# A change to a kernel

A Trainium2 kernel in raw Bass. Each change is traced through the code before it is run; then its result is given, and at the end why.

## The inputs

From the reference program:

~~~python
D_MODEL = 1024
BATCH = 1
SEQ = 1024
DEPTH = 2
A_HEADS = 4
A_QK_DIM = 64
A_V_DIM = 2 * A_QK_DIM
A_QK_COLS = A_HEADS * 2 * A_QK_DIM
A_WIDTH = A_HEADS * A_V_DIM
ROPE_THETA = 500000.0
ROPE_DIM = A_QK_DIM // 4
Q_BLOCK = 128
NEG_INF = -1e30
C_WIDTH = 512
CONV_WIDTH = 3
R_HEADS = 4
R_QK_DIM = 64
R_V_DIM = 2 * R_QK_DIM
R_QK_COLS = R_HEADS * R_QK_DIM
R_WIDTH = R_HEADS * R_V_DIM
R_CHUNK = 128
RET_THETA = 10000.0
N_BRANCH = 3
BRANCH_WIDTH = 512
EPS = 1e-6
SPLIT_SIZES = (A_QK_COLS, A_QK_COLS, A_WIDTH, A_WIDTH,
               C_WIDTH, C_WIDTH, C_WIDTH, C_WIDTH,
               R_QK_COLS, R_QK_COLS, R_WIDTH, R_WIDTH,
               N_BRANCH * D_MODEL)
IN_COLS = sum(SPLIT_SIZES)
D_MIX = D_MODEL
CONV_WIDTH_2 = D_MIX // 4
CONV_GROUPS = 4
CONV_K = 31
MLA_HEADS = 8
MLA_NOPE = 64
MLA_ROPE = 32
MLA_QK = MLA_NOPE + MLA_ROPE
MLA_V = 64
MLA_WIDTH = MLA_HEADS * MLA_V
Q_LORA = 768
KV_LORA = 256
ROPE_THETA_2 = 10000.0
SG_HEADS = 4
SG_CHUNK = 128
def setup_inputs(seed=0):
    out = dict(first_inputs(seed))
    for name, value in second_inputs(seed + 1).items():
        if name != "x":
            out[name + "_2"] = value
    return out
def setup_inputs(seed=0):
    import zlib
    import numpy as np
    out = dict(_drawn_inputs(seed))
    spreads = {}
    factors = {'attn_subln_g': 8.0,
     'final_norm_g': 3.452,
     'conv_b_2': 4.823,
     'conv_ln_g_2': 35.232,
     'conv_ln_b_2': 64.0,
     'conv_pw_b_2': 45.36,
     'q_norm_g_2': 4.593,
     'qk_q_g_2': 5.279,
     'qk_k_g_2': 4.459,
     'sg_ln_g_2': 64.0,
     'sg_ln_b_2': 200.0,
     'sg_b_2': 6.468,
     'branch_norm_g_2': 5.282}
    for name, (base, spread) in spreads.items():
        noise = np.random.default_rng([zlib.crc32(name.encode()), seed]).standard_normal(out[name].shape)
        drawn = base * np.exp(spread * noise) if base else spread * noise
        out[name] = __import__('jax').numpy.asarray(drawn.astype(out[name].dtype))
    for name, factor in factors.items():
        out[name] = (out[name] * factor).astype(out[name].dtype)
    return out
~~~

## The kernel

This version passes the check below. Parts that the changes do not touch are left out, as marked.

~~~python
from contextlib import ExitStack
import numpy as np
import concourse.bass as bass
from concourse import mybir
F32 = mybir.dt.float32
F32R = mybir.dt.float32r
BF16 = mybir.dt.bfloat16
ALU = mybir.AluOpType
ACT = mybir.ActivationFunctionType
AX_X = mybir.AxisListType.X
class Group:
    pass
P = 128
SEQ, D_MODEL, DEPTH = 1024, 1024, 2
KT = D_MODEL // P
NT = SEQ // P
HALF = SEQ // 2
EPS = 1e-6
NEG = -1e30
HEADS = 4
# ... lines 21 to 28 left out
B1_PRELUDE = [("q", 0, 0), ("q", 0, 1), ("sq", 0, 0), ("k", 0, 0), ("sq", 0, 1), ("k", 0, 1), ("sk", 0, 0),
              ("sk", 0, 1), ("v", 0, 0), ("v", 0, 1)]
B1_SLOTS = [([("vt", 0, 0)], [("q", 1, 0)]),
# ... lines 32 to 67 left out
def pieces(slots, heads, h, q, after):
    return [(p[0], h + p[1], p[2]) for p in slots[q][after]
            if 0 <= h + p[1] < heads and (len(p) == 3 or p[3] == (h == heads - 1))]
def all_pieces(prelude, slots, heads):
    out = list(prelude)
    for h in range(heads):
        for q in range(NT):
            out += pieces(slots, heads, h, q, 0) + pieces(slots, heads, h, q, 1)
    return out
def panels_of_block1():
    out = []
    for kind, h, half in all_pieces(B1_PRELUDE, B1_SLOTS, HEADS):
        if kind in ("q", "k", "v", "z") and half == 0:
# ... lines 81 to 85 left out
    for pr in range(HEADS // 2):
# ... lines 87 to 111 left out
    for kind, p, sd, half in all_pair_pieces():
        if kind in ("q", "kv"):
# ... lines 114 to 116 left out
def runs(panels):
    out, off = [], 0
    for p in range(0, len(panels), 2):
# ... lines 120 to 122 left out
        else:
            out.append([p, 1, sizes, off])
        off += sum(sizes)
    return out, off
def uses_of_block1():
    a = [("s", h, q, c) for h in range(HEADS) for q in range(NT) for c in (0, 1)]
# ... lines 129 to 145 left out
    a += [("cq", 0), ("cq", 1), ("cq", 2), ("cq", 3), ("pw", 0), ("pw", 1), ("zm", 0), ("zm", 1), ("sg", 0), ("sg", 1)]
    a += [("cq", 4), ("cq", 5), ("ckv", 0), ("ckv", 1), ("zm", 2), ("zm", 3)]
    t = ["cmean", "smean", "cvar", "svar", "cbn", ("vst", 0), ("vst", 1), "wgt", "sbn", "cqs", "kr", "ckvs",
         "krswap", "mbn"]
    a += [("s", p, i) for p in range(PAIRS) for i in range(STEPS)]
    return a, t
def uses_of_pairs():
# ... lines 153 to 169 stand in the diff
    def buf(self, use):
        return self.at[use] % self.buffers
    def filled(self, L, use, j=0):
# ... lines 173 to 186 stand in the diff
    def upto(self, L, k):
        return self.sem, L * self.per + k + self.before
class Chain:
    def __init__(self, sem, per_layer, base=0):
        self.sem, self.per, self.k, self.L, self.base = sem, per_layer, 0, 0, base
    def step(self, eng, ins):
        ins.then_inc(self.sem, 1)
        self.k += 1
        eng.wait_ge(self.sem, self.L * self.per + self.k + self.base)
    def layer(self, L):
        self.k, self.L = 0, L
# ... lines 198 to 237 left out
def build(nc, per1, per2, x, w1, par1, lamv, finalg, w2, par2, pww, sgw, sgb, consts, ropes, out, xs):
    counts = {}
    with ExitStack() as top:
        def sem(name):
            return top.enter_context(nc.semaphore(name))
        def sb(name, shape, dt=F32):
            return top.enter_context(nc.sbuf_tensor(name, shape, dt))
        X = sb("X", [P, KT, SEQ])
# ... lines 246 to 257 left out
        psA = top.enter_context(nc.psum_tensor("psA", [P, 2, SEQ], F32))
        psT = top.enter_context(nc.psum_tensor("psT", [P, 2, SEQ], F32))
# ... lines 260 to 264 left out
        env.maskb, env.rope, env.epsc, env.psA, env.psT = maskb, rope, epsc, psA, psT
# ... lines 266 to 270 left out
def three_pass_half(pe, dst, whi, wlo, rhi, rlo, nk, M, half, begun, arrived=None):
# ... lines 272 to 283 left out
def three_pass(pe, ps, whi, wlo, rhi, rlo, nk, M, begun, first=True, last=True, arrived=None,
# ... lines 285 to 287 left out
    for k in order:
        if arrived is not None:
            arrived(k)
        cols = slice(k * M, (k + 1) * M)
        for w, r, end in ((whi, rhi, False), (whi, rlo, False), (wlo, rhi, True)):
            for h in (0, 1):
                mm = pe.matmul(dst[h], w[:, cols], r[k][:, h * HALF:(h + 1) * HALF],
# ... lines 295 to 332 left out
def first_block(env, per, counts):
    nc, X, Hhi, Hlo, rope, ident, ones = env.nc, env.X, env.Hhi, env.Hlo, env.rope, env.ident, env.ones
    psA, psT, identb, maskb, epsc = env.psA, env.psT, env.identb, env.maskb, env.epsc
    SCALE = A_QK ** -0.5
    with ExitStack() as ctx:
        def sem(name):
            return ctx.enter_context(nc.semaphore("b1_" + name))
        def sb(name, shape, dt=F32):
            return ctx.enter_context(nc.sbuf_tensor("b1_" + name, shape, dt))
# ... lines 342 to 354 left out
        swapr = sb("swapr", [P, P])
        rtab = sb("rtab", [P, K.n - K.dmask])
        rowmax = sb("rowmax", [P, 2])
        negmax = sb("negmax", [P, 2, 2])
        rowsum = sb("rowsum", [P, 2, 2])
        inv = sb("inv", [P, 2, 2])
        credit = sb("credit", [P, 2])
# ... lines 362 to 372 stand in the diff
        s.w_loaded = [sem("w_loaded0"), sem("w_loaded1")]
        consts_in, params_in, mask_in = sem("consts_in"), sem("params_in"), sem("mask_in")
        x_in = [sem("x_in0"), sem("x_in1")]
        x_turned, setup = sem("x_turned"), sem("setup")
        rope_in = Tally(sem("rope_in"), 2 * 16)
        x_ready = Tally(sem("x_ready"), KT)
        out_filled = Tally(sem("out_filled"), KT)
# ... lines 380 to 385 left out
        rotated = Tally(sem("rotated"), 4 * HEADS)
        nmax = Tally(sem("nmax"), HEADS * NT)
        mixed = Tally(sem("mixed"), HEADS * NT)
        a_sq, a_rs, a_out = (Tally(sem(n), 2 * HEADS) for n in ("a_sq", "a_rs", "a_out"))
        b_hi, b_lo = (Tally(sem(n), 2 * HEADS + 2 * B1_TILES) for n in ("b_hi", "b_lo"))
        merged = Tally(sem("merged"), 2 * KT)
        c_out = Tally(sem("c_out"), B1_TILES)
        rk_scaled, r_rot = Tally(sem("rk_scaled"), HEADS // 2), Tally(sem("r_rot"), HEADS)
        r_sq, r_rs, r_out = (Tally(sem(n), HEADS) for n in ("r_sq", "r_rs", "r_out"))
        m_hi, m_lo = Tally(sem("m_hi"), KT), Tally(sem("m_lo"), KT)
        f_sum, f_rs = sem("f_sum"), sem("f_rs")
        dve_step = Chain(sem("dve_step"), per.get("d1", 1), 2)
# ... lines 398 to 400 left out
        WT = X[:, 0:4].rearrange("p a b -> p (a b)").rearrange("p (k q) -> p k q", k=NT)
        PR = [[X[:, 4], X[:, 5]], [X[:, 6], X[:, 7]]]
        TMP, ROT = upad[:, 2:2 + HALF], upad[:, 2 + HALF:]
        SQSUM = wk[:, 7]
        Q, KK, V, R_ROT = wk[:, 0], wk[:, 1], wk[:, 2], wk[:, 7]
        RSQ, R_RAWQ, R_RAWK, R_RAWV = upad[:, 2:], rraw[:, 0], wk[:, 5], rraw[:, 1]
        KZ, SM, KS, ST, QX = wk[:, 4], wk[:, 4], wk[:, 5], wk[:, 6], wk[:, 7]
        DM = rtab[:, 0:HEADS * P].rearrange("p (h c) -> p h c", h=HEADS)
# ... lines 409 to 419 left out
        def head_rows(h):
            return slice((h % 2) * A_QK, (h % 2 + 1) * A_QK)
        def ring_of(use):
            return (A, psA) if use in A.at else (T, psT)
        block = ctx.enter_context(nc.Block())
# ... lines 425 to 439 left out
        def _(pe):
            def panel(L, name, rhi, rlo, nk=KT, j=0, arrived=None):
# ... lines 442 to 446 left out
                else:
                    if A.before(name):
                        pe.wait_ge(*A.room(L, name, j))
                    dst, done = psA[:, A.buf(name)], A.filled_sem
                three_pass(pe, dst, env.Whi[:, p % 2], env.Wlo[:, p % 2], [rhi[:, k] for k in range(nk)],
                           [rlo[:, k] for k in range(nk)], nk, P, s.panel_begun, arrived=arrived).then_inc(done, 1)
            def full(dst, lhsT, rhs, start=True, stop=True):
                for h in (0, 1):
                    c = slice(h * HALF, (h + 1) * HALF)
                    mm = pe.matmul(dst[:, c], lhsT, rhs[:, c], start=start, stop=stop)
                return mm
            def turn(dst, src, blocks):
                for i in range(blocks):
                    mm = pe.transpose(dst[:, i * P:(i + 1) * P], src[:, i * P:(i + 1) * P], ident[:])
                return mm
            def swap(L, use, raw, mat, raw_tile):
                pe.wait_ge(*A.drained(L, raw))
                if T.before(use):
                    pe.wait_ge(*T.room(L, use))
                full(psT[:, T.buf(use)], mat[:], raw_tile).then_inc(T.filled_sem, 1)
            def scores(L, h, q):
                n = (q + 1) * P
                for c in (0, 1):
                    use = ("s", h, q, c)
                    if A.before(use):
                        pe.wait_ge(*A.room(L, use))
                if q == 0:
                    pe.wait_ge(*rotated.upto(L, 4 * h + 4))
                for k0 in range(0, n, HALF):
                    k1 = min(n, k0 + HALF)
                    for c in (0, 1):
                        dst, rows = psA[:, A.buf(("s", h, q, c))], slice(c * A_QK, (c + 1) * A_QK)
                        pe.matmul(dst[:, k0:k1], AQ[h % 2][rows, q * P:n], AK[h % 2][rows, k0:k1], start=True,
                                  stop=k1 < n)
                for c in (0, 1):
                    dst = psA[:, A.buf(("s", h, q, c))]
                    pe.matmul(dst[:, q * P:n], identb[:], maskb[:], start=False, stop=True)\
                        .then_inc(A.filled_sem, 1)
            def piece(L, use):
                def arrived(k):
# ... lines 487 to 496 stand in the diff
                    mm = three_pass_half(pe, psF, env.Whi[:, p % 2], env.Wlo[:, p % 2],
                                         [Hhi[:, k] for k in range(KT)], [Hlo[:, k] for k in range(KT)], KT, P,
                                         half, None if half else s.panel_begun, arrived if use == B1_PRELUDE[0] else None)
                elif kind in ("sq", "sk"):
                    mm = pe.matmul(psF, swapa[:], RAW[:, c], start=True, stop=True)
                elif kind == "vt":
                    mm = turn(psF, RAW[:, c], NT // 2)
                else:
                    pe.wait_ge(*a_sq.upto(L, 2 * h + half + 1))
# ... lines 506 to 513 stand in the diff
                    c0 = max(0, k - 4 * g) * P
                    mm = pe.matmul(psAV[:, c0:], AVAL[h % 2][:, k * P:(k + 1) * P], WT[:, k, c0:],
                                   start=k == 0, stop=k == 4 * g + 3)
                mm.then_inc(AV.filled_sem, 1)
            def attention(L):
                for use in B1_PRELUDE:
                    piece(L, use)
                scores(L, 0, 0)
                for h in range(HEADS):
                    for q in range(NT):
                        if q + 1 < NT:
                            scores(L, h, q + 1)
                        elif h + 1 < HEADS:
                            scores(L, h + 1, 0)
                        for use in pieces(B1_SLOTS, HEADS, h, q, 0):
                            piece(L, use)
                        if q == 4:
# ... lines 531 to 540 stand in the diff
                piece(L, ("ss", HEADS - 1, 1))
            def merge(L, i):
                with pe.Fori(0, KT) as j:
                    panel(L, ("gate", i, 0), Hhi, Hlo, j=j)
                    pe.wait_ge(*b_lo.upto(L, (8, 12)[i]))
                    pe.wait_ge(*b_hi.upto(L, (8, 12)[i]))
                    panel(L, ("branch", i, 0), Bhi, Blo, B1_TILES, j=j)
            def turn_keys(L, pr):
                use = ("ks", pr)
                pe.wait_ge(*rk_scaled.upto(L, pr + 1))
                pe.wait_ge(*T.room(L, use))
                turn(psT[:, T.buf(use)], KZ, NT).then_inc(T.filled_sem, 1)
            def turn_values(L, h):
                use = ("rvt", h)
                pe.wait_ge(*A.drained(L, ("rv", h)))
                pe.wait_ge(*T.room(L, use))
                turn(psT[:, T.buf(use)], R_RAWV, NT).then_inc(T.filled_sem, 1)
            def chunk_scores(L, h):
# ... lines 559 to 561 left out
                pe.wait_ge(*ring.room(L, use))
                for n in range(NT):
                    c = slice(n * P, (n + 1) * P)
                    mm = pe.matmul(ps[:, ring.buf(use), c], KK[rows, c], Q[rows, c], start=True, stop=True)
                mm.then_inc(ring.filled_sem, 1)
            def chunk_states(L, h):
# ... lines 568 to 571 left out
                pe.wait_ge(*T.room(L, use))
                for n in range(NT - 1):
                    mm = pe.matmul(psT[rows, T.buf(use), n * P:(n + 1) * P],
                                   KS[:, n * P + (h % 2) * A_QK:n * P + (h % 2 + 1) * A_QK],
                                   V[:, n * P:(n + 1) * P], start=True, stop=True)
                mm.then_inc(T.filled_sem, 1)
            def chunk_outputs(L, h):
                use, rows = ("ro", h), head_rows(h)
                ring, ps = ring_of(use)
                pe.wait_ge(*ring.room(L, use))
                pe.wait_ge(*ring_of(("rs", h))[0].drained(L, ("rs", h)))
                pe.wait_ge(*T.drained(L, ("kv", h)))
                for n in range(NT):
                    c = slice(n * P, (n + 1) * P)
# ... lines 586 to 588 left out
                mm.then_inc(ring.filled_sem, 1)
            def head_squares(L, h):
                use = ("rss", h)
                pe.wait_ge(*r_sq.upto(L, h + 1))
                pe.wait_ge(*T.room(L, use))
                full(psT[:, T.buf(use)], ones[:], RSQ).then_inc(T.filled_sem, 1)
            pe.wait_ge(consts_in, 64)
            for t in range(NT):
# ... lines 597 to 599 left out
                turn(psA[:, t % 2], wk[:, 2 + t % 2], KT).then_inc(x_turned, 1)
            pe.wait_ge(setup, 1)
            with pe.Fori(0, DEPTH) as L:
                pe.wait_ge(*sq_added.upto(L, KT))
                full(psT[:, 0], ones[:], SQSUM).then_inc(summed.sem, 1)
# ... lines 605 to 665 left out
            full(psT[:, 0], ones[:], SQSUM).then_inc(summed.sem, 1)
        @block.scalar
        def _(act):
            def root(L, use, dst, mean, done, cols=SEQ):
                act.wait_ge(*T.filled(L, use))
                act.activation(dst, psT[:, T.buf(use), 0:cols], ACT.Ln, bias=epsc[:, 0:1], scale=mean)\
                    .then_inc(T.freed(use), 1)
                act.wait_ge(*T.drained(L, use))
                act.activation(dst, dst, ACT.Exp, scale=-0.5).then_inc(done, 1)
            def take(L, use, dst, func=ACT.Copy, j=0):
                act.wait_ge(*A.filled(L, use, j))
                act.activation(dst, psA[:, A.buf(use)], func).then_inc(A.freed(use), 1)
            def exps(L, h, q):
                act.wait_ge(*nmax.upto(L, h * NT + q + 1))
                n = (q + 1) * P
                for c in (0, 1):
                    use = ("s", h, q, c)
                    act.activation(PR[q % 2][c][:, 0:n], psA[:, A.buf(use), 0:n], ACT.Exp,
                                   bias=negmax[:, q % 2, c:c + 1], scale=SCALE,
# ... lines 685 to 691 stand in the diff
                        act.wait_ge(*rotated.upto(L, 4 * h + half + (1 if kind == "k" else 3)))
                    act.activation(RAW[:, c], psF, ACT.Copy).then_inc(F.freed(use), 1)
                elif kind == "z":
                    act.wait_ge(*F.filled(L, use))
                    if h:
                        act.wait_ge(*a_out.upto(L, 2 * h - 1 + half))
                    act.activation(Z[:, c], psF, ACT.Silu).then_inc(F.freed(use), 1)
                    act.preload_act_table_set("natural_log_exp_and_others")
                elif kind == "ss":
                    n = 2 * h + half
                    act.wait_ge(*F.filled(L, use))
                    act.activation(TMP, psF, ACT.Ln, bias=epsc[:, 0:1], scale=1.0 / P).then_inc(F.freed(use), 1)
                    act.wait_ge(*F.drained(L, use))
                    act.activation(TMP, TMP, ACT.Exp, scale=-0.5).then_inc(a_rs.sem, 1)
            def split(L, h, half):
                c = slice(half * HALF, (half + 1) * HALF)
                act.wait_ge(*a_out.upto(L, 2 * h + half + 1))
                act.activation(Bhi[:, h, c], TMP, ACT.Copy).then_inc(b_hi.sem, 1)
            def values(L, h, g):
                act.wait_ge(*AV.filled(L, (h, g)))
                if (h, g) != (0, 0):
                    act.wait_ge(*b_lo.upto(L, 2 * h + g))
                act.activation(TMP, psAV, ACT.Square).then_inc(a_sq.sem, 1)
            def attention(L):
                act.preload_act_table_set("natural_log_exp_and_others")
                for use in B1_PRELUDE:
# ... lines 718 to 720 left out
                for h in range(HEADS):
                    for q in range(NT):
                        if q + 1 < NT:
                            exps(L, h, q + 1)
                        elif h + 1 < HEADS:
                            exps(L, h + 1, 0)
                        for use in late:
                            piece(L, use)
                        for use in pieces(B1_SLOTS, HEADS, h, q, 0):
                            piece(L, use)
                        if q == 4:
# ... lines 732 to 741 stand in the diff
                        for use in pieces(B1_SLOTS, HEADS, h, q, 1):
                            if use[0] == "ss":
                                late.append(use)
                            else:
                                piece(L, use)
                values(L, HEADS - 1, 1)
                piece(L, ("ss", HEADS - 1, 1))
                split(L, HEADS - 1, 1)
            def gates(L, i):
                with act.Fori(0, KT // 2) as jj:
                    for b in (0, 1):
                        use = ("gate", i, b)
                        act.wait_ge(*A.drained(L, ("branch", i, 0), jj * 2 + b - 2))
                        act.wait_ge(*A.filled(L, use, jj * 2))
                        act.activation(wk[:, b], psA[:, A.buf(use)], ACT.Sigmoid).then_inc(A.freed(use), 1)
            def keys(L, pr):
                act.wait_ge(*T.filled(L, ("ks", pr)))
                act.activation(KS, psT[:, T.buf(("ks", pr))], ACT.Copy).then_inc(T.freed(("ks", pr)), 1)
            def head_norm(L, h):
# ... lines 761 to 763 left out
                act.wait_ge(*ring.filled(L, use))
# ... lines 765 to 769 left out
                act.activation(Bhi[:, h], RSQ, ACT.Copy).then_inc(b_hi.sem, 1)
# ... lines 771 to 776 left out
            with act.Fori(0, DEPTH) as L:
# ... lines 778 to 783 left out
                act_step.step(act, act.activation(wk[:, 2], psT[:, 0], ACT.Ln, bias=epsc[:, 0:1],
                                                  scale=1.0 / D_MODEL))
                act.activation(wk[:, 2], wk[:, 2], ACT.Exp, scale=-0.5).then_inc(rstd.sem, 1)
                for j in range(KT):
                    act.wait_ge(*h_scaled.upto(L, j + 1))
                    act.activation(Hhi[:, j], X[:, j], ACT.Copy).then_inc(h_hi.sem, 1)
# ... lines 790 to 793 left out
                act.wait_ge(*rotated.upto(L, 4 * HEADS))
                act.dma_start(rope[:], env.ropes[1]).then_inc(rope_in.sem, 16)
                gates(L, 0)
                for c in range(B1_TILES):
# ... lines 798 to 805 left out
                    act.activation(Bhi[:, c], wk[:, 7], ACT.Copy).then_inc(b_hi.sem, 1)
# ... lines 807 to 829 left out
                for j in range(KT):
                    act.wait_ge(*merged.upto(L, KT + j + 1))
                    act.activation(Hhi[:, j], X[:, j], ACT.Copy).then_inc(m_hi.sem, 1)
# ... lines 833 to 841 left out
            act.activation(wk[:, 2], psT[:, 0], ACT.Ln, bias=epsc[:, 0:1], scale=1.0 / D_MODEL).then_inc(f_sum, 1)
# ... lines 843 to 845 left out
        def _(dve):
            def step(ins):
                dve_step.step(dve, ins)
            def rotate(L, use, raw, raw_tile, dst, done):
                dve.wait_ge(*A.drained(L, raw))
                step(dve.tensor_tensor(dst, raw_tile, rope[:, 0], ALU.mult))
                dve.wait_ge(*T.filled(L, use))
                dve.tensor_tensor(R_ROT, psT[:, T.buf(use)], rope[:, 1], ALU.mult).then_inc(T.freed(use), 1)
                dve.wait_ge(*T.drained(L, use))
                dve.tensor_tensor(dst, dst, R_ROT, ALU.add).then_inc(done, 1)
            def maxima(L, h, q):
                n = (q + 1) * P
                for c in (0, 1):
                    use = ("s", h, q, c)
                    dve.wait_ge(*A.filled(L, use))
                    step(dve.reduce_max(rowmax[:, c:c + 1], psA[:, A.buf(use), 0:n], AX_X))
                dve.tensor_scalar(negmax[:, q % 2], rowmax[:], -SCALE, None, ALU.mult).then_inc(nmax.sem, 1)
            def mix(L, h, q):
                n = (q + 1) * P
                p0, p1 = PR[q % 2][0][:, 0:n], PR[q % 2][1][:, 0:n]
                dve.wait_ge(*A.drained(L, ("s", h, q, 0)))
                dve.wait_ge(*A.drained(L, ("s", h, q, 1)))
                step(dve.reciprocal(inv[:, q % 2], rowsum[:, q % 2]))
                step(dve.tensor_scalar(p1, p1, inv[:, q % 2, 1:2], lam[:, 4:5], ALU.mult, ALU.mult))
                dve.scalar_tensor_tensor(out=p0, in0=p0, scalar=inv[:, q % 2, 0:1], in1=p1, op0=ALU.mult, op1=ALU.add)\
# ... lines 871 to 877 stand in the diff
                    dve.tensor_tensor(ROT, psF, rope[:, 1, c], ALU.mult).then_inc(F.freed(use), 1)
                    step(dve.tensor_tensor(dst, RAW[:, c], rope[:, 0, c], ALU.mult))
                    dve.wait_ge(*F.drained(L, use))
                    dve.tensor_tensor(dst, dst, ROT, ALU.add).then_inc(rotated.sem, 1)
                    dve.wait_ge(*rotated.upto(L, 4 * h + half + (1 if kind == "sq" else 3)))
                elif kind == "vt":
                    dve.wait_ge(*F.filled(L, use))
                    dve.tensor_copy(AVAL[h % 2][:, c], psF).then_inc(F.freed(use), 1)
                elif kind == "ss":
                    n = 2 * h + half
                    dve.wait_ge(*a_rs.upto(L, n + 1))
                    dve.scalar_tensor_tensor(out=TMP, in0=psAV, scalar=gcol[:, 0:1], in1=TMP, op0=ALU.mult,
                                             op1=ALU.mult).then_inc(AV.freed((h, half)), 1)
                    dve.wait_ge(*AV.drained(L, (h, half)))
                    dve.wait_ge(*F.drained(L, ("z", h, half)))
                    dve.tensor_tensor(TMP, TMP, Z[:, c], ALU.mult).then_inc(a_out.sem, 1)
            def split(L, h, half):
                c = slice(half * HALF, (half + 1) * HALF)
# ... lines 896 to 898 left out
            def attention(L):
                for use in B1_PRELUDE:
# ... lines 901 to 903 left out
                for h in range(HEADS):
                    for q in range(NT):
# ... lines 906 to 908 left out
                        elif h + 1 < HEADS:
# ... lines 910 to 913 left out
                        for after in (0, 1):
                            for use in pieces(B1_SLOTS, HEADS, h, q, after):
                                if use[0] == "ss":
                                    late.append(use)
# ... lines 918 to 921 left out
                piece(L, ("ss", HEADS - 1, 1))
                split(L, HEADS - 1, 1)
            def merge(L, i):
                with dve.Fori(0, KT // 2) as jj:
                    for b in (0, 1):
                        use, j = ("branch", i, b), jj * 2 + b
                        dve.wait_ge(*A.filled(L, use, jj * 2))
                        dve.wait_ge(*A.drained(L, ("gate", i, b), jj * 2))
                        if i == 0:
                            dve.tensor_tensor(tile_of(X, j), wk[:, b], psA[:, A.buf(use)], ALU.mult)\
                                .then_inc(A.freed(use), 1)
                        else:
                            dve.tensor_tensor(wk[:, 2 + b], wk[:, b], psA[:, A.buf(use)], ALU.mult)\
                                .then_inc(A.freed(use), 1)
# ... lines 936 to 938 left out
            def last_merge(L):
                dve.wait_ge(*merged.upto(L, KT))
                for j in range(KT + 1):
                    if j < KT:
                        use = ("branch", 2, j)
                        dve.wait_ge(*A.filled(L, use))
                        dve.wait_ge(*A.drained(L, ("gate", 2, j)))
                        dve.tensor_tensor(wk[:, j], wk[:, j], psA[:, A.buf(use)], ALU.mult)\
                            .then_inc(A.freed(use), 1)
# ... lines 948 to 953 left out
            def values(L, h):
                use = ("rvt", h)
                dve.wait_ge(*T.filled(L, use))
                dve.tensor_copy(V, psT[:, T.buf(use)]).then_inc(T.freed(use), 1)
            def masked(L, h):
                use = ("rs", h)
                ring, ps = ring_of(use)
                dve.wait_ge(*ring.filled(L, use))
                dve.tensor_tensor(by_chunk(SM), by_chunk(ps[:, ring.buf(use)]), every_chunk(DM[:, h]), ALU.mult)\
                    .then_inc(ring.freed(use), 1)
            def states(L, h):
# ... lines 965 to 967 left out
                dve.wait_ge(*T.filled(L, use))
                step(dve.tensor_copy(ST[rows, P:2 * P], kv[rows, 0:P]))
                for n in range(1, NT - 1):
                    ins = dve.scalar_tensor_tensor(out=ST[rows, (n + 1) * P:(n + 2) * P],
# ... lines 972 to 975 left out
                    else:
                        ins.then_inc(T.freed(use), 1)
            def head_tail(L, h):
# ... lines 979 to 981 left out
                dve.tensor_tensor(RSQ, ps[:, ring.buf(use)], RSQ, ALU.mult).then_inc(ring.freed(use), 1)
# ... lines 983 to 1011 left out
            with dve.Fori(0, DEPTH) as L:
# ... lines 1013 to 1038 left out
                for c in range(B1_TILES):
                    dve.wait_ge(*A.filled(L, ("cc", c)))
                    dve.wait_ge(*A.drained(L, ("cx", c)))
                    dve.tensor_tensor(upad[:, 2:], psA[:, A.buf(("cc", c))], wk[:, 4], ALU.mult)\
                        .then_inc(A.freed(("cc", c)), 1)
# ... lines 1044 to 1099 left out
def second_block(env, per, counts):
    nc, X, Hhi, Hlo, rope, ident, ones = env.nc, env.X, env.Hhi, env.Hlo, env.rope, env.ident, env.ones
    psA, psT, identb, maskb, epsc = env.psA, env.psT, env.identb, env.maskb, env.epsc
    SCALE = M_QK ** -0.5
    with ExitStack() as ctx:
        def sem(name):
            return ctx.enter_context(nc.semaphore("b2_" + name))
        def sb(name, shape, dt=F32):
            return ctx.enter_context(nc.sbuf_tensor("b2_" + name, shape, dt))
# ... lines 1109 to 1125 left out
        A = Ring("b2A", a_uses, lambda n: ctx.enter_context(nc.semaphore(n)))
        T = Ring("b2T", t_uses, lambda n: ctx.enter_context(nc.semaphore(n)))
        tp, av, f = uses_of_pairs()
        TP = Ring("b2TP", tp, lambda n: ctx.enter_context(nc.semaphore(n)), 1)
        AV = Ring("b2AV", av, lambda n: ctx.enter_context(nc.semaphore(n)), 1)
        F = Ring("b2F", f, lambda n: ctx.enter_context(nc.semaphore(n)), 1)
        psTP, psAV, psF = psT[:, 0], psT[:, 1, 0:HALF], psT[:, 1, HALF:]
# ... lines 1133 to 1165 left out
        dve_step = Chain(sem("dve_step"), per.get("d2", 1), 3)
# ... lines 1167 to 1176 left out
        Q, PR = [wk[:, 4], wk[:, 5]], [wk[:, 10], wk[:, 11]]
# ... lines 1178 to 1185 left out
        WT = [t.rearrange("p a b -> p (a b)").rearrange("p (k q) -> p k q", k=NT) for t in (X[:, 2:6], wk[:, 14:18])]
# ... lines 1187 to 1210 left out
        def _(pe):
            def panel(L, name, nk=KT, M=P, j=0, tiles=None, dst=None, done=None, first=True, last=True, arrived=None,
# ... lines 1213 to 1215 left out
                if dst is None:
                    if A.before(name):
                        pe.wait_ge(*A.room(L, name, j))
                    dst, done = psA[:, A.buf(name)], A.filled_sem
# ... lines 1220 to 1230 left out
            def turn(dst, src, blocks):
                for i in range(blocks):
                    mm = pe.transpose(dst[:, i * P:(i + 1) * P], src[:, i * P:(i + 1) * P], ident[:])
                return mm
            def pair_sum(L, use, tiles):
                pe.wait_ge(*T.room(L, use))
                full(psT[:, T.buf(use)], ones[:], tiles[0], True, False)
                full(psT[:, T.buf(use)], ones[:], tiles[1], False, True).then_inc(T.filled_sem, 1)
            def total(L, use, sums):
                pe.wait_ge(*T.room(L, use))
                full(psT[:, T.buf(use)], ones[:], sums).then_inc(T.filled_sem, 1)
            def scores(L, p, i):
                q, sd = i // 2, i % 2
                use, keys = ("s", p, i), (K0[p % 2][sd], K1[sd])
                pe.wait_ge(*A.room(L, use))
# ... lines 1246 to 1249 left out
                for g in range(q // 4 + 1):
                    k0, k1 = g * HALF, min(n, (g + 1) * HALF)
                    pe.matmul(dst[:, k0:k1], Q[sd][:, q * P:n], keys[g][:, 0:k1 - k0], start=True, stop=k1 < n)
                pe.matmul(dst[:, q * P:n], identb[:], maskb[:], start=False, stop=True).then_inc(A.filled_sem, 1)
            def piece(L, use):
# ... lines 1255 to 1264 left out
                elif kind == "st":
                    pe.wait_ge(*F.drained(L, ("q", p, sd, half)))
                else:
                    pe.wait_ge(*F.drained(L, ("kv", p, sd, half)))
                if F.before(use):
                    pe.wait_ge(*F.room(L, use))
# ... lines 1271 to 1287 left out
                mm.then_inc(F.filled_sem, 1)
            def values(L, p, g):
                pe.wait_ge(*TP.drained(L, (p, 8 * g + 7)))
                pe.wait_ge(*F.drained(L, ("vt", p, 1, g)))
                if AV.before((p, g)):
                    pe.wait_ge(*AV.room(L, (p, g)))
# ... lines 1294 to 1299 left out
                mm.then_inc(AV.filled_sem, 1)
            def attention(L):
# ... lines 1302 to 1305 left out
                for p in range(PAIRS):
                    for i in range(STEPS):
# ... lines 1308 to 1317 left out
                        if TP.before((p, i)):
                            pe.wait_ge(*TP.room(L, (p, i)))
                        pe.wait_ge(*mixed.upto(L, p * STEPS + i + 1))
                        turn(psTP, PR[i % 2], i // 2 + 1).then_inc(TP.filled_sem, 1)
# ... lines 1322 to 1324 left out
            with pe.Fori(0, DEPTH) as L:
                pe.wait_ge(*sq_added.upto(L, KT))
                full(psT[:, 0], ones[:], SQSUM).then_inc(summed.sem, 1)
# ... lines 1328 to 1347 left out
                for m in (0, 1):
                    pe.wait_ge(*A.room(L, ("pw", m)))
# ... lines 1350 to 1352 left out
                    mm.then_inc(A.filled_sem, 1)
# ... lines 1354 to 1356 left out
                for t in (0, 1):
                    pe.wait_ge(*s_act.upto(L, t + 1))
                    pe.wait_ge(*T.room(L, ("vst", t)))
                    turn(psT[:, T.buf(("vst", t))], VG[:, t], NT).then_inc(T.filled_sem, 1)
                pe.wait_ge(*T.room(L, "wgt"))
                for g in range(4):
                    mm = pe.transpose(psT[:, T.buf("wgt"), g * P:(g + 1) * P], sgw[:, g], ident[:])
                mm.then_inc(T.filled_sem, 1)
                panel(L, ("zm", 1))
                pe.wait_ge(*T.drained(L, "wgt"))
                for t in (0, 1):
                    pe.wait_ge(*T.drained(L, ("vst", t)))
                    pe.wait_ge(*A.room(L, ("sg", t)))
# ... lines 1370 to 1374 left out
                    mm.then_inc(A.filled_sem, 1)
# ... lines 1376 to 1383 left out
                pe.wait_ge(*T.room(L, "kr"))
                panel(L, ("kr", 0), KT // 2, P, dst=psT[:, T.buf("kr")], last=False)
                panel(L, ("kr", 1), KT // 2, P, tiles=range(KT // 2, KT), dst=psT[:, T.buf("kr")],
                      done=T.filled_sem, first=False)
# ... lines 1388 to 1391 left out
                pe.wait_ge(*T.room(L, "krswap"))
                full(psT[BOTH, T.buf("krswap")], swapm[QK, :], KR[QK]).then_inc(T.filled_sem, 1)
                panel(L, ("zm", 3), tile_read=h_read.sem)
                pe.wait_ge(*T.room(L, "mbn"))
                attention(L)
                pe.wait_ge(*m_added.upto(L, 3))
                full(psT[:, T.buf("mbn")], ones[:], MSUM).then_inc(T.filled_sem, 1)
# ... lines 1399 to 1411 left out
        def _(act):
            def root(L, use, dst, mean, done, rows=slice(0, P)):
                act.preload_act_table_set("natural_log_exp_and_others")
                act.wait_ge(*T.filled(L, use))
                act.activation(dst[rows], psT[rows, T.buf(use)], ACT.Ln, bias=epsc[rows, 0:1], scale=mean)\
                    .then_inc(T.freed(use), 1)
                act.wait_ge(*T.drained(L, use))
                act.activation(dst[rows], dst[rows], ACT.Exp, scale=-0.5).then_inc(done, 1)
            def take(L, use, dst, func=ACT.Copy):
                act.wait_ge(*A.filled(L, use))
                act.activation(dst, psA[:, A.buf(use)], func).then_inc(A.freed(use), 1)
# ... lines 1423 to 1433 left out
            def exps(L, p, i):
# ... lines 1435 to 1437 left out
                act.activation(PR[sd][:, 0:n], psA[:, A.buf(use), 0:n], ACT.Exp, bias=negmax[:, sd:sd + 1],
                               scale=q_root[:, p % 2, sd, 1, q:q + 1], accum_out=rowsum[:, sd:sd + 1])\
                    .then_inc(A.freed(use), 1)
            def piece(L, use):
# ... lines 1442 to 1445 left out
                act.wait_ge(*F.filled(L, use))
                if kind == "q":
                    act.activation(QSQ[QK], psF[QK], ACT.Square)
                    act.activation(Q[sd][:, c], psF, ACT.Copy, scale=cur[:, C2.qg:C2.qg + 1]).then_inc(F.freed(use), 1)
                elif kind == "kv":
# ... lines 1451 to 1453 left out
                    act.activation(RAWKV, psF, ACT.Copy).then_inc(F.freed(use), 1)
                elif kind == "st":
                    r = half_root[:, sd, half]
                    act.activation(r, psF[:, 0:NT // 2], ACT.Ln, bias=epsc[:, 0:1], scale=1.0 / M_QK)\
                        .then_inc(F.freed(use), 1)
                    act.wait_ge(*F.drained(L, use))
                    act.activation(r, r, ACT.Exp, scale=-0.5).then_inc(q_rs.sem, 1)
                elif kind == "ks":
                    act.activation(RK, psF, ACT.Ln, bias=epsc[:, 0:1], scale=1.0 / M_QK).then_inc(F.freed(use), 1)
                    act.wait_ge(*F.drained(L, use))
# ... lines 1464 to 1468 left out
            def attention(L):
# ... lines 1470 to 1472 left out
                for p in range(PAIRS):
                    for i in range(STEPS):
# ... lines 1475 to 1481 left out
                        act.wait_ge(*TP.filled(L, (p, i)))
                        act.activation(WT[i % 2][:, 0:q + 1, (q % 4) * P:(q % 4 + 1) * P],
                                       psTP[:, 0:(q + 1) * P].rearrange("p (k c) -> p k c", c=P),
                                       ACT.Copy).then_inc(TP.freed((p, i)), 1)
# ... lines 1486 to 1490 left out
                        if p == PAIRS - 1 and i in (6, 8, 10, 12):
                            j = Y_ORDER[i // 2 - 3]
                            act.activation(Hhi[:, j], X[:, j], ACT.Copy).then_inc(y_hi.sem, 1)
# ... lines 1494 to 1498 left out
            with act.Fori(0, DEPTH) as L:
# ... lines 1500 to 1513 left out
                for j in range(KT):
                    act.wait_ge(*h_scaled.upto(L, j + 1))
                    act.activation(Hhi[:, j], X[:, j], ACT.Copy).then_inc(h_hi.sem, 1)
# ... lines 1517 to 1600 left out
        def _(dve):
            def step(ins):
# ... lines 1603 to 1620 left out
            def taps(L, t, k0, k1):
# ... lines 1622 to 1625 left out
                for k in range(max(k0, 1), k1):
                    ins = dve.scalar_tensor_tensor(out=YC[:, t], in0=ypad[:, t, k:k + SEQ],
# ... lines 1628 to 1872 left out
    for col, size, half in ((K.swapa, 64, 8), (K.swapr, 64, 32)):
# ... lines 1874 to 1896 left out
    for n, inv, half, size, base in ((0, inv_a, 8, 64, 0), (1, inv_r, 32, 64, 0), (2, inv_m, 16, 128, 64)):
# ... lines 1898 to 1970 left out
~~~

## The check

Each version is built for the chip and then run in the instruction-level simulator with its race detector on. The run must end, and the outputs must be finite and agree with the reference within bounds. A version can fail by a data race, a semaphore race, a deadlock, NaN or inf, wrong values, a read of memory that it has not written, or a refusal by the build. The simulator fills memory that was never written with NaN and refuses most reads of bytes that still belong to an earlier tile. The race detector takes semaphore waits and drains, with what follows from them, as order. Queue order serves between TensorE's matmuls and transposes, except in the row-tile case below; on another engine it does not order a compute instruction's write after an earlier compute instruction's read, whatever the distance. It also counts as data races, when nothing orders them, two engines on one PSUM bank and 32-partition quadrant, reads included; two matmuls from different row tiles of one tiling mode into one bank and quadrant; and two Pool instructions in which different Q7 cores both read or both write the same 16 partitions, the cores being counted from each operand's start partition. A wait on an engine's compute instruction covers its earlier compute instructions. Most reads of SBUF or PSUM bytes last written under another tensor's name are refused, padding included.

## Change 1, to the kernel above

~~~diff
--- before.py
+++ after.py
@@ -153,17 +153,20 @@
     tp = [(p, i) for p in range(PAIRS) for i in range(STEPS)]
     av = [(p, g) for p in range(PAIRS) for g in (0, 1)]
     return tp, av, all_pair_pieces()
+def turns(*step):
+    return [("t", *step, part) for part in range(step[-1] // 4 + 1)]
 def uses_of_attention(prelude, slots, heads):
-    tp = [(h, q) for h in range(heads) for q in range(NT)]
     av = [(h, g) for h in range(heads) for g in (0, 1)]
-    f = all_pieces(prelude, slots, heads)
-    if ("ss", heads - 2, 1) in f:
-        f.append(("ss", heads - 1, 1))
-    return tp, av, f
+    f = list(prelude)
+    for h in range(heads):
+        for q in range(NT):
+            f += pieces(slots, heads, h, q, 0) + turns(h, q) + pieces(slots, heads, h, q, 1)
+    f.append(("ss", heads - 1, 1))
+    return av, f
 class Ring:
     def __init__(self, name, uses, sem, buffers=2):
-        assert len(uses) % buffers == 0, (name, len(uses))
         self.n, self.buffers = len(uses), buffers
+        self.per = [len(uses[b::buffers]) for b in range(buffers)]
         self.at = {u: i for i, u in enumerate(uses)}
         self.filled_sem = sem(f"{name}_filled")
         self.drained_sem = [sem(f"{name}{b}_drained") for b in range(buffers)]
@@ -173,14 +176,17 @@
         return self.filled_sem, L * self.n + self.at[use] + 1 + 2 * j
     def drained(self, L, use, j=0):
         u = self.at[use]
-        return self.drained_sem[u % self.buffers], L * (self.n // self.buffers) + u // self.buffers + 1 + j
+        return self.drained_sem[u % self.buffers], L * self.per[u % self.buffers] + u // self.buffers + 1 + j
     def before(self, use):
         return self.at[use] >= self.buffers
     def room(self, L, use, j=0):
         u = self.at[use]
-        return self.drained_sem[u % self.buffers], L * (self.n // self.buffers) + u // self.buffers + j
+        return self.drained_sem[u % self.buffers], L * self.per[u % self.buffers] + u // self.buffers + j
     def freed(self, use):
         return self.drained_sem[self.at[use] % self.buffers]
+    def last_of(self, *uses):
+        return [max((u for u in uses if self.buf(u) == b), key=self.at.get)
+                for b in sorted({self.buf(u) for u in uses})]
 class Tally:
     def __init__(self, sem, per_layer, before=0):
         self.sem, self.per, self.before = sem, per_layer, before
@@ -362,11 +368,13 @@
         a_uses, t_uses = uses_of_block1()
         A = Ring("b1A", a_uses, lambda n: ctx.enter_context(nc.semaphore(n)))
         T = Ring("b1T", t_uses, lambda n: ctx.enter_context(nc.semaphore(n)))
-        tp, av, f = uses_of_attention(B1_PRELUDE, B1_SLOTS, HEADS)
-        TP = Ring("b1TP", tp, lambda n: ctx.enter_context(nc.semaphore(n)), 1)
+        av, f = uses_of_attention(B1_PRELUDE, B1_SLOTS, HEADS)
         AV = Ring("b1AV", av, lambda n: ctx.enter_context(nc.semaphore(n)), 1)
-        F = Ring("b1F", f, lambda n: ctx.enter_context(nc.semaphore(n)), 1)
-        psTP, psAV, psF = psT[:, 0], psT[:, 1, 0:HALF], psT[:, 1, HALF:]
+        F = Ring("b1F", f, lambda n: ctx.enter_context(nc.semaphore(n)), 3)
+        psAV = psT[:, 1, HALF:]
+        def bank(use):
+            b = F.buf(use)
+            return psT[:, b // 2, b % 2 * HALF:(b % 2 + 1) * HALF]
         NP = len(P1)
         s = Group()
         s.credit, s.w_split, s.w_hi, s.panel_begun = credit, sem("w_split"), sem("w_hi"), sem("panel_begun")
@@ -487,10 +495,14 @@
                     pe.wait_ge(*h_hi.upto(L, k + 1))
                     pe.wait_ge(*h_lo.upto(L, k + 1))
                 kind, h, half = use
-                c = slice(half * HALF, (half + 1) * HALF)
+                c, psF = slice(half * HALF, (half + 1) * HALF), bank(use)
                 if kind in ("q", "k", "v", "z"):
                     p = PAN1[("a" + kind, h)]
                     pe.wait_ge(s.w_split, L * NP + p + 3)
+                if kind in ("sq", "sk", "vt"):
+                    source = ({"sq": "q", "sk": "k", "vt": "v"}[kind], h, half)
+                    if F.buf(source) != F.buf(use):
+                        pe.wait_ge(*F.drained(L, source))
                 if F.before(use):
                     pe.wait_ge(*F.room(L, use))
                 if kind in ("q", "k", "v", "z"):
@@ -506,8 +518,8 @@
                     mm = pe.matmul(psF, ones[:], TMP, start=True, stop=True)
                 mm.then_inc(F.filled_sem, 1)
             def values(L, h, g):
-                pe.wait_ge(*TP.drained(L, (h, 4 * g + 3)))
-                pe.wait_ge(*F.drained(L, ("vt", h, 1)))
+                for use in F.last_of(("t", h, 4 * g + 3, g), ("vt", h, 1)):
+                    pe.wait_ge(*F.drained(L, use))
                 if AV.before((h, g)):
                     pe.wait_ge(*AV.room(L, (h, g)))
                 for k in range(4 * g + 4):
@@ -531,10 +543,11 @@
                             values(L, h, 0)
                         if q == 0 and h:
                             values(L, h - 1, 1)
-                        if TP.before((h, q)):
-                            pe.wait_ge(*TP.room(L, (h, q)))
                         pe.wait_ge(*mixed.upto(L, h * NT + q + 1))
-                        turn(psTP, PR[q % 2][0], q + 1).then_inc(TP.filled_sem, 1)
+                        for use in turns(h, q):
+                            k0 = 4 * use[-1]
+                            pe.wait_ge(*F.room(L, use))
+                            turn(bank(use), PR[q % 2][0][:, k0 * P:], min(4, q + 1 - k0)).then_inc(F.filled_sem, 1)
                         for use in pieces(B1_SLOTS, HEADS, h, q, 1):
                             piece(L, use)
                 values(L, HEADS - 1, 1)
@@ -685,7 +698,7 @@
                                    accum_out=rowsum[:, q % 2, c:c + 1]).then_inc(A.freed(use), 1)
             def piece(L, use):
                 kind, h, half = use
-                c = slice(half * HALF, (half + 1) * HALF)
+                c, psF = slice(half * HALF, (half + 1) * HALF), bank(use)
                 if kind in ("q", "k", "v"):
                     act.wait_ge(*F.filled(L, use))
                     if kind != "q":
@@ -732,10 +745,12 @@
                             values(L, h, 0)
                         if q == 0 and h:
                             values(L, h - 1, 1)
-                        act.wait_ge(*TP.filled(L, (h, q)))
-                        act.activation(WT[:, 0:q + 1, (q % 4) * P:(q % 4 + 1) * P],
-                                       psTP[:, 0:(q + 1) * P].rearrange("p (k c) -> p k c", c=P),
-                                       ACT.Copy).then_inc(TP.freed((h, q)), 1)
+                        for use in turns(h, q):
+                            k0, k1 = 4 * use[-1], min(q + 1, 4 * use[-1] + 4)
+                            act.wait_ge(*F.filled(L, use))
+                            act.activation(WT[:, k0:k1, (q % 4) * P:(q % 4 + 1) * P],
+                                           bank(use)[:, 0:(k1 - k0) * P].rearrange("p (k c) -> p k c", c=P),
+                                           ACT.Copy).then_inc(F.freed(use), 1)
                         for _, head, half in late:
                             split(L, head, half)
                         late = []
@@ -871,7 +886,7 @@
                     .then_inc(mixed.sem, 1)
             def piece(L, use):
                 kind, h, half = use
-                c = slice(half * HALF, (half + 1) * HALF)
+                c, psF = slice(half * HALF, (half + 1) * HALF), bank(use)
                 if kind in ("sq", "sk"):
                     dst = (AQ if kind == "sq" else AK)[h % 2][:, c]
                     dve.wait_ge(*F.filled(L, use))
~~~

### Trace

1. Hunks in order.
 - `turns` is added. `uses_of_attention` drops `tp`, interleaves `("t", h, q, part)` uses into `f`, and appends `("ss", heads - 1, 1)` without a condition.
 - `Ring` loses its divisibility assert. It gains `per`, one count per buffer, used in `drained` and `room`, and the helper `last_of`.
 - TP disappears. F gets 3 buffers, `psAV` moves to `psT[:, 1, HALF:]`, and `bank(use)` maps buffer 0 to `psT[:, 0, 0:512]`, 1 to `psT[:, 0, 512:]` and 2 to `psT[:, 1, 0:512]`.
 - PE `piece` gets a local `psF` and a wait on its source's drain. PE `values` waits through `last_of`. PE turns are split into parts of at most four blocks.
 - ACT and DVE `piece` take `psF` from `bank`. The ACT copy into `WT` is split by part.

2. Geometry. One buffer is 512 fp32, 2 KiB, which the Trainium skill's PSUM page gives as one bank. `psT` holds four banks: three for F and one for AV. Does any buffer straddle a bank or meet `psAV`? Buffers 0, 1 and 2 are the first three banks and AV is the fourth. Engines working on different buffers are therefore on different banks.

3. Ring arithmetic. The prelude gets q00=b0, q01=b1, sq00=b2, k00=b0, sq01=b1, k01=b2, sk00=b0, sk01=b1, v00=b2, v01=b0. Slot 0 then gives vt00=b1, t(0,0,0)=b2, q10=b0. `room` for use u asks for `L * per[b] + u // 3`, the number of earlier uses of that buffer. For k00 (u=3) that is 1, reached by q00's drain. In layer 1 the base is `per[b]`, exact for each buffer even when `n` is not a multiple of 3. `filled` stays on one semaphore with `L * self.n`. A and T keep two buffers, and their even counts make `per` equal to the old `n // 2`.

4. Does the order of `f` match PE issue? PE runs pieces(…, 0), then values, the turns, and pieces(…, 1); the final ss follows the loop. `f` is built in the same sequence, values not being F uses. The old code appended the same final ss under a condition, and PE issues that use explicitly, so it must have been in the ring already. Order and counts agree.

5. `drained_sem[b]` is incremented by both ACT and DVE. Can increments swap? Use u+3 is filled only after `F.room`, which waits for u's drain; the turns wait unconditionally and come at index 11 or later. Drains of one buffer are therefore chained through PE, and each value has one possible increment. Uses 0 to 2 skip the wait in layer 1. Before them, PE passes `h_hi` (at `arrived`), which follows the root read of `psT[:, 0]` and, on ACT and DVE, all of the previous layer's attention work. No semaphore race follows.

6. One F buffer used to make every drain imply all earlier ones. Which waits leaned on that?
 - sq, sk and vt read RAW, written by the q, k and v drain. The new wait covers different buffers: sq00 on b2 waits for q00 on b0, and vt00 on b1 waits for v00 on b2. For sq01 and q01, both b1, `room` of sq01 is q01's drain.
 - DVE's RAW read follows `F.filled(sq)`, hence the source's drain.
 - ACT overwrites RAW with k or v after `rotated`, which covers both the swap matmul and the DVE read. It writes the next q after `F.filled(q)`; PE issued vt(0,0) before q(1,0).
 - DVE's `F.drained(("z", h, half))` uses z's own buffer and count.
 - `ROT` is protected by the DVE `rotated` wait.

7. `values`. For g=0 the names are ("t",h,3,0) and ("vt",h,1). For g=1 they are ("t",h,7,1) and vt; part 1 exists since 7 // 4 + 1 = 2. If both share a buffer, `last_of` keeps the later, whose fill already waited for the earlier drain. Otherwise both are waited on. The t drain is ACT's last needed copy, and a wait on it covers the earlier parts; vt(h,1) covers vt(h,0) on DVE. All of `WT` and `AVAL` is ordered.

8. Turn data by hand. At q=0, one part: block 0 goes to columns 0:128. At q=4, part 0 turns blocks 0–3; part 1 has `k0=4`, min(4, 1) = 1 block from `PR[...][:, 512:]`. ACT copies it to `WT[:, 4:5, 0:128]`. At q=7, part 1 turns blocks 4–7, 512 columns, a full bank, into `WT[:, 4:8, 384:512]`. Sizes match and only written columns are read. ACT waits for `filled` of every part before a later `exps` rewrites that `PR`. At q=4, ACT `values` waits `AV.filled` before rewriting WT columns.

9. Could the merged ring deadlock? In the prelude, PE's k01 needs sq00's DVE drain, which needs only q00; v00 needs k01's ACT drain, which needs sq01's rotation; all of these are earlier on PE. Closed there.
 In the loop, a piece waiting on a piece three back asks no more than the old single buffer did. A piece waiting on t needs ACT's copy, which ACT does before that slot's after-pieces. A turn waiting on an ss from the slot before needs ACT's `late` loop, which precedes the copies and needs only `exps`, whose scores PE issues first.

10. One suspicion remains: a turn whose `room` is a DVE drain from the same slot, with DVE stuck in `split` on ACT's `b_hi`, issued after the copies. It needs three pieces before the turns, or two before a part 1, and DVE's split ahead of those pieces. Those slot lists and DVE lines 906–913 and 918–921 are left out. The one printed slot has one piece on each side. At that spacing part 0 waits on t(q-1), and part 1 on a piece of the slot before, which DVE finishes before `mix(q)`. No cycle appears in the printed lines.

11. Leftovers. `tp`, TP and `psTP` have no printed user left in block 1; `psF` is local in all three `piece` functions, and block 2 has its own. After attention, T's reuse of `psT` follows the waits on `b_lo` and `b_hi`: ACT's last split follows all its F and AV reads, and DVE's last split likewise follows its own. PE places those waits in `merge`; its position among the first T uses is left out. The new transposes are plain fp32 full-row ones as before, so no operand rule changes.

12. Weighing. Nothing found is a certain fault. The riskiest new access is the sq/sk/vt read of RAW across buffers, closed by `if F.buf(source) != F.buf(use): pe.wait_ge(*F.drained(L, source))`. The residual risk is a hang through unseen slot lists. The forecast is that the version passes.

Verdict before the run: it passes the check (chance of passing: 85 in 100).

### Result

The version passed the check. It also gave the right result on a Trainium2 chip.

## Why change 1 passed

A near version failed with a data race:

~~~text
RaceCondition: Single-core race (core 0)
READ(b1_wk) without proper synchronization with prior op WRITE(b1_wk) which is Activation instruction #22, but this READ is only synchronized with Activation instructions through #20.
Prior Instruction I-5391 : ACT Activation wait:S[b1F_filled]>=R[Activation_tmp_5388] out=[dt.float32@b1_wk_set+7168:[[8192, 128], [1, 512]]] in=[dt.float32@psT_set:[[2048, 128], [1, 512]], 0, 1, 0] func=ActivationFunctionType.Copy  update:S[b1F0_drained]++1
[cut]
~~~

From that version to this one:

~~~diff
--- before.py
+++ after.py
@@ -500,4 +500,8 @@
                     p = PAN1[("a" + kind, h)]
                     pe.wait_ge(s.w_split, L * NP + p + 3)
+                if kind in ("sq", "sk", "vt"):
+                    source = ({"sq": "q", "sk": "k", "vt": "v"}[kind], h, half)
+                    if F.buf(source) != F.buf(use):
+                        pe.wait_ge(*F.drained(L, source))
                 if F.before(use):
                     pe.wait_ge(*F.room(L, use))
~~~

With one F buffer, every `F.room` wait also covered the previous use's drain. The change sets `F = Ring("b1F", f, ..., 3)`, so a swap or turn often sits on another buffer than the use that wrote its RAW half. By the printed prelude, ("q", 0, 0) is use 0 on buffer 0 and ("sq", 0, 0) is use 2 on buffer 2. `F.before` is false for use 2, so it gets no room wait at all. The line that orders it is `pe.wait_ge(*F.drained(L, source))`, under `if F.buf(source) != F.buf(use):`. Where the buffers agree, the room wait covers the source's drain; for sq01 and q01 it is that drain itself.

The near version lacks only these lines. Its message names an ACT Copy from psT at offset 0 into b1_wk at 7168, updating `b1F0_drained`: the drain of a buffer-0 use into a first half. The reader is not named. Likely it is the sq00 matmul on `RAW[:, c]`: of the prelude's pairs, q00 with sq00 is the only one whose source is in buffer 0 and whose reader is elsewhere. That the read is synchronized only through ACT #20, while the write is #22, fits. The rule is the check's own: only semaphore waits and drains, with what follows from them, order accesses of different engines.

The trace in hindsight. The forecast was right. Step 6 decided it: it asked which waits leaned on the single buffer and paired sq00 on b2 with q00 on b0, the pair the near version's message likely shows. The indices in step 3, the parts in steps 7 and 8 and the three-back distances in step 10 recount correctly. Step 10's doubt about a hang rested on left-out slot lists and DVE lines; the pass settles it for the simulator, and the right result on a chip speaks for that run. Step 11 left open PE's first T uses after attention; the simulator pass settles that too. Step 5's claim about the previous layer's attention work also rested partly on left-out lines.

To carry over. When a PSUM ring goes from one buffer to several, list each wait that stood in for an earlier use's drain, and check that every reader of what that drain wrote, here a matmul on RAW, now waits for it by name, shares its buffer, or follows it through another wait.
